# A change to a kernel

A Trainium2 kernel in raw Bass. Each change is traced through the code before it is run; then its result is given, and at the end why.

## The inputs

From the reference program:

~~~python
D_MODEL = 1024
BATCH = 1
SEQ = 256
DEPTH = 2
GRID_W = 64
CTX_LEN = 256
EPS = 1e-6
F_FLOOR = 1e-20
N_MOD = 6
HG_WIDTH = 512
HG_HEADS = 4
HG_DIM = HG_WIDTH // HG_HEADS
CHUNK = 16
SC_WIDTH = 512
SC_HALF = SC_WIDTH // 2
CONV_W = 3
IN_COLS = 5 * HG_WIDTH + 3 * SC_WIDTH
SPLITS = tuple(HG_WIDTH * i for i in range(1, 6)) + (5 * HG_WIDTH + SC_WIDTH, 5 * HG_WIDTH + 2 * SC_WIDTH)
PEER_HEADS = 8
PEER_QDIM = 256
PEER_HALF = PEER_QDIM // 2
N_KEYS = 128
N_EXPERTS = N_KEYS * N_KEYS
PEER_TOPK = 16
PEER_BLOCK = 128
N_MIXERS = 3
N_LAYERS_A = (DEPTH + 2) // N_MIXERS
N_LAYERS_B = (DEPTH + 1) // N_MIXERS
N_LAYERS_C = DEPTH // N_MIXERS
HEAD_DIM = 64
N_HEADS = D_MODEL // (2 * HEAD_DIM)
V_HEAD_DIM = 2 * HEAD_DIM
Q_BLOCK = 128
ROPE_THETA = 10000.0
D_FF = 4 * D_MODEL
HYENA_EMB_DIM = 33
HYENA_FILTER_ORDER = 64
HYENA_SHORT_WIDTH = 3
HYENA_DECAY_TARGET = 1e-2
HYENA_FAST_DECAY_PCT = 0.3
HYENA_SLOW_DECAY_PCT = 1.5
CONV_WIDTH = 31
NORM_EPS = 1e-6
LN_EPS = 1e-5
def setup_inputs(seed=0):
    out = dict(first_inputs(seed))
    for name, value in second_inputs(seed + 1).items():
        if name != "x":
            out[name + "_2"] = value
    return out
def setup_inputs(seed=0):
    import zlib
    import numpy as np
    out = dict(_drawn_inputs(seed))
    spreads = {}
    factors = {'ctx': 15.378,
     'c_ctx': 6.63,
     'norm_mlp_post_2': 2.872,
     'attn_lambda_2': 8.0,
     'attn_subln_2': 21.499,
     'hy_b_in_2': 4.31,
     'hy_b_short_2': 5.367,
     'hy_filt_freq_2': 3.697,
     'hy_b_out_2': 64.0,
     'norm_mix_pre_2': 2.779,
     'norm_mix_post_2': 2.839}
    for name, (base, spread) in spreads.items():
        noise = np.random.default_rng([zlib.crc32(name.encode()), seed]).standard_normal(out[name].shape)
        drawn = base * np.exp(spread * noise) if base else spread * noise
        out[name] = jnp.asarray(drawn.astype(out[name].dtype))
    for name, factor in factors.items():
        out[name] = (out[name] * factor).astype(out[name].dtype)
    return out
~~~

## The kernel

This version passes the check below. Parts that the changes do not touch are left out, as marked.

~~~python
from contextlib import ExitStack
import numpy as np
import concourse.bass as bass
from concourse import mybir
from concourse.alu_op_type import AluOpType as ALU
ACT = mybir.ActivationFunctionType
AX = mybir.AxisListType.X
F32 = mybir.dt.float32
U32 = mybir.dt.uint32
U8 = mybir.dt.uint8
P = 128
T = 256
NT = T // P
D = 1024
KT = D // P
CW = 512
GRID_W = 64
# ... lines 18 to 20 left out
PH, PK, TOPK = 8, 128, 16
NSEL = PH * TOPK
NEXP = PK * PK
# ... lines 24 to 26 left out
AH, AD = 8, 64
LAM_INIT = 0.8 - 0.6
FF = 4096
EMB, ORDER = 33, 64
GROUP = 4
NGRP = NSEL // GROUP
ALLGRP = NT * NGRP
# ... lines 34 to 37 left out
        self.eng, self.sem, self.n = eng, sem, 0
    def do(self, ins):
        self.n += 1
        ins.then_inc(self.sem, 1)
    def settle(self):
        self.eng.wait_ge(self.sem, self.n)
# ... lines 44 to 46 left out
def program(nc, A, out):
# ... lines 48 to 50 left out
    def sem(name):
        return ctx.enter_context(nc.semaphore(name))
    with ctx:
        ring = sb("ring", [P, 2, KT, CW])
        xs = sb("xs", [P, NT, D])
        cs = sb("cs", [P, NT, D])
# ... lines 57 to 66 left out
        iota16 = sb("iota16", [P, TOPK])
# ... lines 68 to 73 left out
        eps = sb("eps", [P, 1])
        ARENA = 27776
        arena = sb("arena", [P, ARENA])
        ps = ctx.enter_context(nc.psum_tensor("ps", [P, 8, 512], F32))
# ... lines 78 to 81 left out
            def take(self, *dims):
                n = int(np.prod(dims))
                flat = arena[:, self.at:self.at + n]
                self.at += n
                assert self.at <= ARENA, self.at
                if len(dims) == 1:
                    return flat
                names = "abcd"[:len(dims)]
                return flat.rearrange(f"p ({' '.join(names)}) -> p {' '.join(names)}",
                                      **{k: v for k, v in zip(names, dims)})
# ... lines 92 to 118 left out
        score_mm = sem("score_mm")
        score_out = sem("score_out")
        gate_sub = sem("gate_sub")
        gate_exp = sem("gate_exp")
        picks = sem("picks")
        pgate_in = sem("pgate_in")
        peer_out = sem("peer_out")
        idx_ready = sem("idx_ready")
        gathers_sent = sem("gathers_sent")
        u_full = [sem(f"u_full{s}") for s in range(GROUP)]
        v_full = [sem(f"v_full{s}") for s in range(2 * GROUP)]
        dot_done = sem("dot_done")
        gelu_done = sem("gelu_done")
        coef_ready = sem("coef_ready")
        axpy_done = sem("axpy_done")
# ... lines 134 to 139 left out
        s_bias = sem("s_bias")
        s_exp = sem("s_exp")
        a_ready = sem("a_ready")
        a_turned = sem("a_turned")
# ... lines 144 to 149 stand in the diff
        f_mm = sem("f_mm")
        f_arg = sem("f_arg")
        f_lin = sem("f_lin")
        f_red = sem("f_red")
# ... lines 154 to 211 left out
        X, C = 0, 1
        rows = {}
# ... lines 214 to 262 left out
        sc = a.take(2 * PH, PK)
        eqs = sc.rearrange("p j k -> p (j k)").rearrange("p (n a) -> p n a", a=TOPK)
        cand = a.take(PH, TOPK, TOPK)
        vals = a.take(PH, 2, TOPK)
        vidx = a.take(PH, 2, TOPK).bitcast(U32)
        vidx_f = a.take(PH, 2, TOPK)
        top = a.take(PH, TOPK)
        pos = a.take(PH, TOPK).bitcast(U32)
        pos2 = a.take(2, NSEL).bitcast(U32)
        pos_f = a.take(2, NSEL)
        sel = a.take(2, NSEL)
        eidx_f = a.take(NSEL)
        zsum = a.take(PH)
# ... lines 276 to 278 left out
        gates = a.take(2, NT, NSEL)
        eidx = a.take(2, NT, NSEL).bitcast(U32)
        ubuf = a.take(GROUP, D)
        vbuf = a.take(2 * GROUP, D)
        acc = a.take(D)
        dots = a.take(2 * GROUP)
        coef = a.take(2 * GROUP)
        u_idx = a.take(2, GROUP).bitcast(U32)
        v_idx = a.take(2, GROUP).bitcast(U32)
# ... lines 288 to 290 left out
        kT = a.take(AH, 2 * T)
        assert a.at <= MAIN
        qN, kxN = a.take(NT, D), a.take(NT, D)
        qT = a.take(AH, T)
        prob = a.take(2, 2, 2 * T)
        aT = a.take(2, 4, P)
        oN = a.take(NT, D)
        rope_tmp = a.take(D)
        cosT, sinT = a.take(NT, AD), a.take(NT, 2, 2, 16)
        subln = a.take(P)
# ... lines 301 to 306 stand in the diff
        yM = a.take(NT, D)
        a = Area()
        zT = a.take(24, T)
# ... lines 310 to 330 left out
        consts = [
# ... lines 332 to 335 left out
            (xs[:, :, :], A["x"].rearrange("(t p) d -> p t d", p=P)),
        ]
        N_CONSTS = len(consts)
        att_tabs = [
            (cosT, A["rope_cos"].rearrange("(t p) d -> p t d", p=P)),
            (sinT.rearrange("p t c x f -> p t (c x f)"), A["rope_sin"].rearrange("(t p) d -> p t d", p=P)),
            (subln, A["attn_subln"].partition_broadcast(P)),
# ... lines 343 to 354 left out
        N_HY_TABS = len(hy_tabs)
        block = ctx.enter_context(nc.Block())
        def run(*stages):
# ... lines 358 to 364 stand in the diff
            while g <= ALLGRP:
                plain = NGRP - g % NGRP if g % NGRP >= 2 else 0
                if more or plain < 2:
                    segment(p, g)
                    g += 1
                    due += rate[0]
                    while more and due >= rate[1]:
                        due -= rate[1]
                        more = next(pieces, pieces) is not pieces
                else:
                    n = plain // 2 * 2
                    segments(p, g, n)
                    g += n
            run(pieces)
# ... lines 379 to 382 left out
        def _(sp):
# ... lines 384 to 400 left out
            def modulation(l):
                L = L_mod[l]
                with sp.Fori(0, L.n // 2) as i:
                    for u in range(2):
                        chunk(L, i * 2 + u, i, u)
                        sp.wait_ge(mod_stored[u], i * 16 + 16 * (6 * l + 1))
                        sp.dma_start(mod_io[0:2, u, :], A["b_mod4"][l, bass.ds(i * (2 * CW) + u * CW, CW)].partition_broadcast(2)
                                     ).then_inc(bias_in[u], 16)
# ... lines 409 to 430 left out
            sp.dma_start(cs[:, :, :], A["ctx_2"].rearrange("(t p) d -> p t d", p=P)).then_inc(ctx2_in, 16)
# ... lines 432 to 456 left out
        def _(pe):
            pe.sem_inc(ring_done, 2)
# ... lines 459 to 494 left out
            def turn(name, src, ready, value):
                r = turn_no[name]
                for t in range(NT):
                    pe.wait_ge(ready, value(t))
                    if r:
                        pe.wait_ge(tr_out, 4 * r)
                    for half in range(2):
                        for j in range(4):
                            k = 4 * half + j
                            mm = pe.transpose(ps[:, 4 + 2 * t + half, j * P:(j + 1) * P],
                                              src[:, t, k * P:(k + 1) * P], ident[:, :])
                        mm.then_inc(tr_done, 1)
# ... lines 507 to 509 left out
            def modulation(l):
                L = L_mod[l]
                with pe.Fori(0, L.n // 2) as i:
                    for u in range(2):
                        s, e = enter(L, u, i, L.e0 + u), L.e0 + u
                        o = ps[0:2, 2 * (e % 2), :]
                        for k in range(KT):
                            mm = pe.matmul(o, condS[:, k, 2 * (l // 2):2 * (l // 2) + 2], ring[:, s, k, :],
                                           start=k == 0, stop=k == KT - 1)
                        mm.then_inc(ring_done, 1)
            def mixer(m):
                L = L_in[m]
                n = {0: 0, 1: 1, 3: 2}.get(m)
                def part(c, lo, hi):
# ... lines 524 to 537 left out
                def level(j):
                    pe.wait_ge(lev_ready, 9 * n + j + 1)
                    for h in range(HEADS):
                        cols = slice(h * P, (h + 1) * P)
# ... lines 542 to 602 left out
            def peer(p):
# ... lines 604 to 606 left out
                for t in range(NT):
                    if t:
                        pe.wait_ge(score_out, NT * p + t)
# ... lines 610 to 612 left out
                    mm.then_inc(score_mm, 1)
            def attention():
                for j in range(NT * AH):
                    h, t = j // NT, j % NT
                    b, par = 4 + 2 * (j % 2), j % 2
                    if j >= 2:
                        pe.wait_ge(s_exp, 2 * (j - 1))
                    for half in range(2):
                        ds_ = slice(half * AD, (half + 1) * AD)
                        mm = pe.matmul(ps[:, b + half, :], qT[ds_, h, t * P:(t + 1) * P], kT[ds_, h, :], start=True, stop=True)
# ... lines 623 to 625 left out
                attention_out(NT * AH - 1)
            def attention_out(j):
                h, par = j // NT, j % 2
                pe.wait_ge(a_ready, j + 1)
                for kt in range(4):
                    mm = pe.transpose(ps[:, par, kt * P:(kt + 1) * P], prob[:, par, 0, kt * P:(kt + 1) * P], ident[:, :])
                mm.then_inc(a_turned, 1)
# ... lines 633 to 638 stand in the diff
                mm.then_inc(ao_mm, 1)
            def mlp(i):
                turn_norm(f"n_m{i}")
                features(L_up[i], hT)
# ... lines 643 to 649 left out
            modulation(0)
            for j, name in enumerate(("c0", "x0")):
                turn_norm("n_" + name)
                mixer(j)
                turn_norm("p_" + name)
                peer(j)
            modulation(1)
            turn_norm("n_c1")
            mixer(2)
            modulation(2)
            modulation(3)
            turn_norm("n_x1")
            mixer(3)
            turn_norm("p_x1")
            peer(2)
            turn_norm("n_kv")
            tokens(L_kv, hT)
            turn("kc", kcN, bank_free, lambda t: L_kv.e0 + 2 + 2)
            wall_at(pe, 0)
            turn_norm("n_q")
            tokens(L_qkv, hT)
            turn("q", qN, heads_in, lambda t: t + 1)
# ... lines 672 to 678 stand in the diff
            mlp(0)
            wall_at(pe, 2)
            pe.wait_ge(tab_in, 16 * (N_ATT_TABS + N_HY_TABS))
            for j in range(3):
# ... lines 683 to 695 left out
            def spectrum(srcs, n):
                for part in range(2):
                    if n or part:
                        pe.wait_ge(k_out, 2 * n + part)
# ... lines 700 to 735 left out
        def _(act):
            st = Steps(act, act_step)
            roots = [0]
            def root(col):
                roots[0] += 1
                act.wait_ge(ms_ready, roots[0])
                act.activation(stat[:, col:col + NT], stat[:, col:col + NT], ACT.Sqrt, bias=eps[:, 0:1]).then_inc(root_ready, 1)
# ... lines 743 to 745 left out
            act.sem_inc(bank_free, 2)
            for s in range(2):
                act.sem_inc(mod_stored[s], 16)
# ... lines 749 to 757 left out
            def copy_tokens(L, c, dst):
                chunk_there(L, c)
                e = L.e0 + c
                act.activation(dst, ps[:, 2 * (e % 2):2 * (e % 2) + 2, :], ACT.Copy).then_inc(bank_free, 1)
            def turn(name, dst):
                r = turn_no[name]
                for q in range(4):
                    t, half = q // 2, q % 2
                    act.wait_ge(tr_done, 4 * r + q + 1)
                    act.activation(dst[:, 4 * half:4 * half + 4, t * P:(t + 1) * P],
                                   ps[:, 4 + q, :].rearrange("p (j t) -> p j t", j=4), ACT.Copy).then_inc(tr_out, 1)
            def norm_pieces(name):
                root(0)
                yield
                turn(name, hT)
                yield
            def modulation(l):
                L = L_mod[l]
                for c in range(L.n):
                    s = c % 2
                    act.wait_ge(bank_free, L.e0 + c + 3)
                    act.dma_start(mods[l, :, c * CW:(c + 1) * CW], mod_io[0:2, s, :]).then_inc(mod_stored[s], 16)
                    yield
            def mixer(m):
                L = L_in[m]
                for c, s, k in ((0, SF, KF), (1, SB, KB)):
                    chunk_there(L, c)
                    act.activation(s.rearrange("p h t -> p (h t)"), pair(L.e0 + c), ACT.Sigmoid)
                    act.activation(k.rearrange("p h t -> p (h t)"), pair(L.e0 + c), ACT.Sigmoid,
                                   scale=-1.0).then_inc(bank_free, 1)
                    yield
                if m == 2:
                    copy_tokens(L, 2, ivN)
                    yield
                else:
                    n = {0: 0, 1: 1, 3: 2}[m]
                    copy_features(L, 2, Q)
                    yield
                    copy_tokens(L, 3, ivN)
                    yield
                    yield
                    for c, dst, func in ((4, CG, ACT.Copy), (5, HV, ACT.Copy), (6, BG, ACT.Copy), (7, G, ACT.Silu)):
                        copy_features(L, c, dst, func)
                        yield
                        if c < 7:
                            yield
                    act.wait_ge(o_done, n + 1)
                    act.activation(OSQ.rearrange("p h t -> p (h t)"), ps[:, 4:6, :].rearrange("p a b -> p (a b)"),
                                   ACT.Square).then_inc(o_sq, 1)
                    yield
                    act.wait_ge(o_ms, n + 1)
                    act.activation(ORS.rearrange("p h t -> p (h t)"), ps[:, 6:8, :].rearrange("p a b -> p (a b)"),
                                   ACT.Sqrt, bias=eps[:, 0:1]).then_inc(o_root, 1)
                    yield
                if m in (0, 2):
                    k = m // 2
                    act.wait_ge(kr_turned, k + 1)
                    act.activation(KRN.rearrange("p d s h k -> p (d s) (h k)"), ps[:, 4:8, :], ACT.Copy).then_inc(kr_out, 1)
                    yield
                    act.wait_ge(st_done, k + 1)
                    act.activation(states[:, :, :, :].rearrange("p d h v -> p d (h v)"), ps[:, 4:6, :],
                                   ACT.Copy).then_inc(st_out, 1)
                    yield
                if m != 2:
                    yield
                    yield
            def peer_queries(p):
# ... lines 825 to 842 stand in the diff
                act.activation(coef[:, s], dots[:, s], ACT.Gelu).then_inc(gelu_done, 1)
            def segment(p, g):
                if g < ALLGRP:
                    gelu(ALLGRP * p, g)
            def segments(p, g, n):
                with act.Fori(0, n // 2) as i:
                    for u in range(2):
                        gelu(ALLGRP * p, g + u, i)
            def kv_pieces():
                for c, dst in enumerate((kcN[:, :, 0:CW], kcN[:, :, CW:D], vN[:, 0:NT, 0:CW], vN[:, 0:NT, CW:D])):
                    copy_tokens(L_kv, c, dst)
                    yield
                turn("kc", kT[:, :, 0:T])
                yield
            def attention():
                for j in range(NT * AH):
                    b, par = 4 + 2 * (j % 2), j % 2
# ... lines 860 to 862 left out
                    for half in range(2):
                        act.activation(prob[:, par, half, :], ps[:, b + half, :], ACT.Exp, scale=AD ** -0.5,
                                       bias=a_small[:, par, half:half + 1],
                                       accum_out=a_small[:, par, 2 + half:3 + half]).then_inc(s_exp, 1)
# ... lines 867 to 872 stand in the diff
                if j >= 2:
# ... lines 874 to 884 stand in the diff
                for c in range(8):
                    h = hidT[:, 4 * c:4 * c + 4, :]
                    copy_features(L, c, h, ACT.Relu)
                    act.wait_ge(bank_free, L.e0 + c + 3)
                    act.activation(h, h, ACT.Square).then_inc(hid, 1)
                L = L_down[i]
                for c in range(2):
                    act.wait_ge(ring_done, L.g0 + 4 * c + 3 + 3)
                    e = L.e0 + c
                    act.activation(yM[:, :, c * CW:(c + 1) * CW], ps[:, 2 * (e % 2):2 * (e % 2) + 2, :],
                                   ACT.Copy).then_inc(bank_free, 1)
                root(2)
# ... lines 897 to 908 stand in the diff
            for c, dst in enumerate((qN[:, :, 0:CW], qN[:, :, CW:D], kxN[:, :, 0:CW], kxN[:, :, CW:D],
                                     vN[:, NT:, 0:CW], vN[:, NT:, CW:D])):
                copy_tokens(L_qkv, c, dst)
            act.wait_ge(lam_sums, 2)
            act.activation(stat[:, 8:10], stat[:, 8:10], ACT.Exp).then_inc(lam_exps, 1)
            turn("q", qT)
            turn("kx", kT[:, :, T:2 * T])
            attention()
            turn("ao", hT)
# ... lines 918 to 925 left out
            for j in range(3):
                act.wait_ge(f_mm, j + 1)
                act.activation(f_x[0:ORDER, :], ps[0:ORDER, 4, 0:T], ACT.Identity, scale=f_b[0:ORDER, 3:4],
                               bias=f_b[0:ORDER, 4 + j:5 + j]).then_inc(f_lin, 1)
                act.wait_ge(f_red, j + 1)
                act.activation(f_hid[0:ORDER, :], f_x[0:ORDER, :], ACT.Sin).then_inc(f_sin, 1)
            def spectrum(dst, n):
                for part in range(2):
                    act.wait_ge(k_mm, 2 * n + part + 1)
                    act.activation(dst[:, part].rearrange("p t (c d) -> p (t c) d", c=2), ps[:, 4:8, :],
                                   ACT.Copy).then_inc(k_out, 1)
# ... lines 937 to 948 left out
            for q in range(4):
                act.wait_ge(tr_done, 4 * r + q + 1)
                act.activation(vNat[:, q // 2, (q % 2) * 512:(q % 2 + 1) * 512], ps[:, 4 + q, :], ACT.Copy).then_inc(tr_out, 1)
# ... lines 952 to 957 left out
        def _(dve):
            st = Steps(dve, dve_step)
            roots = [0]
            dve.sem_inc(axpy_done, 2 * GROUP)
            dve.sem_inc(dot_done, GROUP)
# ... lines 963 to 967 left out
            dve.tensor_tensor(lb[:, 1], lb[:, 1], oml[:, 0], ALU.subtract).then_inc(lam_sums, 1)
# ... lines 969 to 992 left out
            def norm(name, src):
# ... lines 994 to 1002 left out
                for t in range(NT):
                    dve.tensor_tensor(hN[:, t, :], hN[:, t, :], vec[:, SHIFT, :], ALU.add).then_inc(normed, 1)
                dve.wait_ge(normed, NT * (norm_no[name] + 1))
                dve.sem_inc(vec_used, 1)
            def norm_pieces(name, src):
                norm(name, src)
                yield
                yield
            def gated(name, L, dst, tmp):
                dve.wait_ge(vec_full, rows_in[name])
                for c in range(2):
                    cols = slice(c * CW, (c + 1) * CW)
# ... lines 1015 to 1028 left out
                dve.sem_inc(vec_used, 1)
                yield
            def post(name, y):
# ... lines 1032 to 1045 left out
                dve.sem_inc(vec_used, 1)
# ... lines 1047 to 1069 left out
            def mixer(m):
# ... lines 1071 to 1165 left out
                name, dst, tmp = (("r_c0", cs, hA), ("r_x0", xs, hB), None, ("r_x1", xs, hA))[m]
                yield from gated(name, L_out[m], dst, tmp)
            def top16(values, index, source, rows_):
                for j in rows_:
                    st.do(dve.max(values(j)[:, 0:8], source(j)))
                st.settle()
                for j in rows_:
                    st.do(dve.max_index(index(j)[:, 0:8], values(j)[:, 0:8], source(j)))
                st.settle()
                for j in rows_:
                    st.do(dve.match_replace(source(j), values(j)[:, 0:8], source(j), NEG))
                st.settle()
                for j in rows_:
                    st.do(dve.max(values(j)[:, 8:16], source(j)))
                st.settle()
                for j in rows_:
                    st.do(dve.max_index(index(j)[:, 8:16], values(j)[:, 8:16], source(j)))
                st.settle()
# ... lines 1184 to 1240 stand in the diff
                    col = (u % 2) * GROUP + s
                    dve.wait_ge(u_full[s], i * 32 + 16 * (K + u + 1))
                    dve.tensor_tensor_reduce(ubuf[:, s, :], ubuf[:, s, :], peer_buf[p][:, t, :], 1.0, 0.0, ALU.mult,
                                             ALU.add, dots[:, col:col + 1]).then_inc(dot_done, 1)
            def accumulate(p, t, K, u, i=0):
                grp = slice((u % 2) * GROUP, (u % 2 + 1) * GROUP)
                dve.wait_ge(gelu_done, i * 2 + (K + u + 1))
                first = u % NGRP == 0
                g0 = (u % NGRP) * GROUP
                col = slice(g0, g0 + GROUP) if isinstance(i, int) else bass.ds(i * (2 * GROUP) + g0, GROUP)
                dve.tensor_tensor(coef[:, grp], coef[:, grp], gates[:, p % 2, t, col], ALU.mult).then_inc(coef_ready, 1)
                dve.wait_ge(coef_ready, i * 2 + (K + u + 1))
                for s in range(GROUP):
                    v = (u % 2) * GROUP + s
                    dve.wait_ge(v_full[v], i * 16 + 16 * ((K + u) // 2 + 1))
                    dve.wait_ge(axpy_done, i * (2 * GROUP) + (GROUP * (K + u) + s + 2 * GROUP))
                    c = coef[:, v:v + 1]
                    if first and s == 0:
                        ins = dve.tensor_scalar(acc, vbuf[:, v, :], c, None, ALU.mult)
                    else:
                        ins = dve.scalar_tensor_tensor(acc, vbuf[:, v, :], c, acc, ALU.mult, ALU.add)
                    ins.then_inc(axpy_done, 1)
            def flush(p, t):
                dve.wait_ge(axpy_done, GROUP * (ALLGRP * p + NGRP * (t + 1)) + 2 * GROUP)
# ... lines 1265 to 1276 left out
            def segment(p, g):
                if g < ALLGRP:
                    dot_products(p, g // NGRP, ALLGRP * p, g)
                if g > 0:
                    accumulate(p, (g - 1) // NGRP, ALLGRP * p, g - 1)
                    if g % NGRP == 0:
                        flush(p, g // NGRP - 1)
            def segments(p, g, n):
                with dve.Fori(0, n // 2) as i:
                    for u in range(2):
                        dot_products(p, g // NGRP, ALLGRP * p, g + u, i)
                        accumulate(p, g // NGRP, ALLGRP * p, g + u - 1, i)
            def modulation(l):
                L = L_mod[l]
                for c in range(L.n):
                    e, s = L.e0 + c, c % 2
                    dve.wait_ge(ring_done, L.g0 + c + 3)
                    dve.wait_ge(bias_in[s], 16 * (6 * l + c // 2 + 1))
                    dve.tensor_tensor(mod_io[0:2, s, :], mod_io[0:2, s, :], ps[0:2, 2 * (e % 2), :], ALU.add).then_inc(bank_free, 1)
                    yield
            def kv_pieces():
# ... lines 1298 to 1312 stand in the diff
                ins = dve.scalar_tensor_tensor(xs[:, t, :], xs[:, t, :], stat[:, t:t + 1], vec[:, GAIN, :], ALU.mult, ALU.mult)
                if t < NT - 1:
                    st.do(ins)
            ins.then_inc(resid, 1)
            dve.wait_ge(resid, resid_no["final"] + 1)
            dve.sem_inc(vec_used, 1)
            wall_at(dve, 0)
            norm("n_q", xs)
            dve.wait_ge(tab_in, 16 * N_ATT_TABS)
            for j in range(2):
                ins = dve.tensor_tensor_reduce(lam_tmp[:, j, :], lam_in[:, 2 * j, :], lam_in[:, 2 * j + 1, :], 1.0, 0.0,
                                               ALU.mult, ALU.add, stat[:, 8 + j:9 + j])
# ... lines 1325 to 1327 left out
            st.do(dve.tensor_scalar(subln, subln, 1.0 - LAM_INIT, None, ALU.mult))
            for src, e in ((qN, L_qkv.e0 + 1), (kxN, L_qkv.e0 + 3)):
                dve.wait_ge(bank_free, e + 3)
                for t in range(NT):
                    v = src[:, t, :]
                    a4 = v.rearrange("p (h c x f) -> p h c x f", h=2 * AH, c=2, x=2)
                    o4 = rope_tmp.rearrange("p (h c x f) -> p h c x f", h=2 * AH, c=2, x=2)
                    for x in range(2):
                        st.do(dve.tensor_tensor(o4[:, :, :, x, :], a4[:, :, :, 1 - x, :],
                                                sinT[:, t, :, x, :].unsqueeze(1).to_broadcast([P, 2 * AH, 2, 16]), ALU.mult))
                    st.settle()
                    vh = v.rearrange("p (h d) -> p h d", d=AD)
                    st.do(dve.tensor_tensor(vh, vh, cosT[:, t, :].unsqueeze(1).to_broadcast([P, 2 * AH, AD]), ALU.mult))
                    st.settle()
                    dve.tensor_tensor(v, v, rope_tmp, ALU.add).then_inc(heads_in, 1)
                    dve.wait_ge(heads_in, (0 if src is qN else NT) + t + 1)
            dve.wait_ge(lam_exps, 2)
            st.do(dve.tensor_tensor(stat[:, 10:11], stat[:, 8:9], stat[:, 9:10], ALU.subtract))
            st.settle()
            st.do(dve.tensor_scalar(stat[:, 10:11], stat[:, 10:11], -1.0, -LAM_INIT, ALU.mult, ALU.add))
# ... lines 1348 to 1359 stand in the diff
                st.do(dve.tensor_reduce(a_small[:, par, 0:2], ps[:, b:b + 2, :], AX, ALU.max))
                st.settle()
                dve.tensor_scalar(a_small[:, par, 0:2], a_small[:, par, 0:2], -AD ** -0.5, None, ALU.mult).then_inc(s_bias, 1)
# ... lines 1363 to 1365 left out
                st.do(dve.reciprocal(a_small[:, par, 2:4], a_small[:, par, 2:4]))
                st.settle()
                st.do(dve.tensor_scalar(a_small[:, par, 3:4], a_small[:, par, 3:4], stat[:, 10:11], None, ALU.mult))
                st.do(dve.tensor_scalar(prob[:, par, 0, :], prob[:, par, 0, :], a_small[:, par, 2:3], None, ALU.mult))
                st.settle()
# ... lines 1371 to 1376 stand in the diff
            def mlp(i):
                norm(f"n_m{i}", xs)
                dve.wait_ge(bank_free, L_down[i].e0 + 2 + 2)
# ... lines 1380 to 1384 left out
            hi = float(np.float32(TWO_PI))
            lo = float(np.float32(TWO_PI - np.float64(np.float32(TWO_PI))))
            fx, fn = f_x[0:ORDER, :], f_n[0:ORDER, :]
            for j in range(3):
                dve.wait_ge(f_lin, j + 1)
                st.do(dve.tensor_scalar(fn, fx, 1.0 / TWO_PI, ROUND, ALU.mult, ALU.add))
                st.settle()
                st.do(dve.tensor_scalar(fn, fn, ROUND, None, ALU.subtract))
                st.settle()
                st.do(dve.scalar_tensor_tensor(fx, fn, -hi, fx, ALU.mult, ALU.add))
                st.settle()
                st.do(dve.scalar_tensor_tensor(fx, fn, -lo, fx, ALU.mult, ALU.add))
                st.settle()
                dve.tensor_scalar(fx, fx, -float(np.float32(np.pi)), float(np.float32(np.pi)), ALU.max, ALU.min).then_inc(f_red, 1)
# ... lines 1399 to 1441 left out
            dve.tensor_tensor(Yf[:, 1], Yf[:, 1], ytmp, ALU.subtract).then_inc(y_freq, 1)
# ... lines 1443 to 1449 left out
            for c in range(2):
                cols = slice(c * CW, (c + 1) * CW)
                e = L_hout.e0 + c
                dve.wait_ge(ring_done, L_hout.g0 + c + 3)
                for t in range(NT):
                    ins = dve.tensor_tensor(yH[:, t, cols], ps[:, 2 * (e % 2) + t, :], vec[:, SHIFT, cols], ALU.add)
# ... lines 1456 to 1464 left out
        def _(pool):
# ... lines 1466 to 1468 left out
            def rows(buf, s0, table, numbers, full):
                for s in range(GROUP):
                    at = bass.IndirectOffsetOnAxis(ap=numbers[:, s:s + 1], axis=0)
                    pool.indirect_dma_start(buf[:, s0 + s, :], None, table, at).then_inc(full[s0 + s], 16)
            def gathers(p):
                if p:
# ... lines 1475 to 1498 stand in the diff
                gathers(p)
            for s in range(2):
                pool.wait_ge(mod_stored[s], 16 * 13)
# ... lines 1502 to 1511 left out
            pool.dma_start(out.rearrange("b (t p) d -> p (b t) d", p=P), xs[:, :, :]).then_inc(stored, 16)
            pool.wait_ge(stored, 16)
def tables():
    f32 = np.float32
    c = {"ident": np.eye(P, dtype=f32), "mean_mat": np.full((P, P), 1.0 / P, f32)}
    c["eps"] = np.full((P, 1), EPS, f32)
# ... lines 1518 to 1524 left out
    c["iota16"] = np.tile(np.arange(TOPK, dtype=f32), (P, 1))
    inv = f32(10000.0) ** (-np.arange(16, dtype=f32) / f32(16))
    pos = np.stack([np.arange(T) // GRID_W, np.arange(T) % GRID_W], 1).astype(f32)
# ... lines 1528 to 1579 left out
    arrays, A = {}, {}
# ... lines 1581 to 1583 left out
        A[name] = nc.dram_tensor("in_" + name, v.shape, mybir.dt.from_np(v.dtype), kind="ExternalInput").ap()
# ... lines 1585 to 1588 left out
~~~

## The check

Each version is built for the chip and then run in the instruction-level simulator with its race detector on. The run must end, and the outputs must be finite and agree with the reference within bounds. A version can fail by a data race, a semaphore race, a deadlock, NaN or inf, wrong values, a read of memory that it has not written, or a refusal by the build. The simulator fills memory that was never written with NaN and refuses most reads of bytes that still belong to an earlier tile. The race detector takes semaphore waits and drains, with what follows from them, as order. Queue order serves between TensorE's matmuls and transposes, except in the row-tile case below; on another engine it does not order a compute instruction's write after an earlier compute instruction's read, whatever the distance. It also counts as data races, when nothing orders them, two engines on one PSUM bank and 32-partition quadrant, reads included; two matmuls from different row tiles of one tiling mode into one bank and quadrant; and two Pool instructions in which different Q7 cores both read or both write the same 16 partitions, the cores being counted from each operand's start partition. A wait on an engine's compute instruction covers its earlier compute instructions. Most reads of SBUF or PSUM bytes last written under another tensor's name are refused, padding included.

## Change 1, to the kernel above

~~~diff
--- before.py
+++ after.py
@@ -144,6 +144,7 @@
         a_out = sem("a_out")
         ao_mm = sem("ao_mm")
         ao_sq = sem("ao_sq")
+        ao_root = sem("ao_root")
         ao_norm = sem("ao_norm")
         y_out = sem("y_out")
         hid = sem("hid")
@@ -301,6 +302,7 @@
         lam_in = a.take(4, AD)
         lam_tmp = a.take(2, AD)
         a_small = a.take(2, 8)
+        ao_ms = a.take(NT * AH)
         yA = oN
         a = Area()
         hidT = a.take(FF // P, T)
@@ -358,7 +360,9 @@
             for stage in stages:
                 for _ in stage:
                     pass
-        RATE = (4, 3), (1, 1), (1, 2)
+        PARTS = 4
+        HQ, NQ = PH // PARTS, NSEL // PARTS
+        RATE = (6, 5), (4, 3), (1, 1)
         def weave(p, rate, segment, segments, *stages):
             pieces = (x for stage in stages for x in stage)
             more, g, due = True, 0, 0
@@ -633,6 +637,7 @@
                 pe.wait_ge(a_out, j + 1)
                 if j >= 2:
                     pe.wait_ge(ao_norm, j - 1)
+                    pe.wait_ge(ao_sq, j - 1)
                 for kt in range(4):
                     mm = pe.matmul(ps[:, 2 + par, 0:P], aT[:, par, kt, :], vN[:, kt, h * P:(h + 1) * P],
                                    start=kt == 0, stop=kt == 3)
@@ -672,7 +677,7 @@
             turn("kx", kxN, heads_in, lambda t: NT + t + 1)
             pe.wait_ge(tr_out, 4 * (turn_no["kx"] + 1))
             attention()
-            turn("ao", oN, ao_norm, lambda t: NT * AH)
+            turn("ao", oN, ao_norm, lambda t: NT * AH + t + 1)
             pe.wait_ge(tr_out, 4 * (turn_no["ao"] + 1))
             tokens(L_ao, hT)
             wall_at(pe, 1)
@@ -825,18 +830,24 @@
                 for c in range(4):
                     copy_features(L_wq[p], c, qrT[:, 4 * c:4 * c + 4, :])
                     yield
-            def peer_tile(p, t):
-                act.wait_ge(score_mm, NT * p + t + 1)
-                if t:
-                    act.wait_ge(picks, NT * p + t)
-                act.activation(sc.rearrange("p j k -> p (j k)"), ps[:, 4:8, :].rearrange("p a b -> p (a b)"),
-                               ACT.Copy).then_inc(score_out, 1)
-                for _ in range(8):
-                    yield
-                act.wait_ge(gate_sub, NT * p + t + 1)
-                act.activation(top, top, ACT.Exp).then_inc(gate_exp, 1)
-                for _ in range(5):
-                    yield
+            def peer_part(p, n):
+                t, q = n // PARTS, n % PARTS
+                if q == 0:
+                    act.wait_ge(score_mm, NT * p + t + 1)
+                    if t:
+                        act.wait_ge(picks, PARTS * (NT * p + t))
+                    act.activation(sc.rearrange("p j k -> p (j k)"), ps[:, 4:8, :].rearrange("p a b -> p (a b)"),
+                                   ACT.Copy).then_inc(score_out, 1)
+                yield
+                yield
+                act.wait_ge(gate_sub, PARTS * NT * p + n + 1)
+                h = slice(q * HQ, (q + 1) * HQ)
+                act.activation(top[:, h, :], top[:, h, :], ACT.Exp).then_inc(gate_exp, 1)
+                yield
+                yield
+                yield
+            def peer_parts(p):
+                return [peer_part(p, n) for n in range(1, NT * PARTS)]
             def gelu(K, u, i=0):
                 s = slice((u % 2) * GROUP, (u % 2 + 1) * GROUP)
                 act.wait_ge(dot_done, i * (2 * GROUP) + (GROUP * (K + u + 1) + GROUP))
@@ -867,6 +878,8 @@
                     if j >= 1:
                         attention_out(j - 1)
                 attention_out(NT * AH - 1)
+                act.wait_ge(ao_sq, NT * AH)
+                act.activation(ao_ms, ao_ms, ACT.Sqrt, scale=1.0 / P, bias=eps[:, 0:1]).then_inc(ao_root, 1)
             def attention_out(j):
                 par = j % 2
                 act.wait_ge(a_turned, j + 1)
@@ -874,11 +887,8 @@
                     act.wait_ge(ao_mm, j - 1)
                 act.activation(aT[:, par].rearrange("p a b -> p (a b)"), ps[:, par, :], ACT.Copy).then_inc(a_out, 1)
                 act.wait_ge(ao_mm, j + 1)
-                st.do(act.activation(rope_tmp[:, par * P:(par + 1) * P], ps[:, 2 + par, 0:P], ACT.Square,
-                                     accum_out=a_small[:, par, 4:5]))
-                st.settle()
-                act.activation(a_small[:, par, 4:5], a_small[:, par, 4:5], ACT.Sqrt, scale=1.0 / P,
-                               bias=eps[:, 0:1]).then_inc(ao_sq, 1)
+                act.activation(rope_tmp[:, par * P:(par + 1) * P], ps[:, 2 + par, 0:P], ACT.Square,
+                               accum_out=ao_ms[:, j:j + 1]).then_inc(ao_sq, 1)
             def mlp(i):
                 turn_norm(f"n_m{i}")
                 L = L_up[i]
@@ -897,12 +907,12 @@
             act.wait_ge(lam_sums, 1)
             act.activation(lb[:, :, :, :], lb[:, :, :, :], ACT.Exp).then_inc(lam_exps, 1)
             run(modulation(0))
-            run(norm_pieces("n_c0"), mixer(0), norm_pieces("p_c0"), peer_queries(0), peer_tile(0, 0))
-            weave(0, RATE[0], segment, segments, peer_tile(0, 1), norm_pieces("n_x0"), mixer(1), norm_pieces("p_x0"),
-                  peer_queries(1), peer_tile(1, 0), peer_tile(1, 1), modulation(1))
-            weave(1, RATE[1], segment, segments, norm_pieces("n_c1"), mixer(2), modulation(2), modulation(3))
-            run(norm_pieces("n_x1"), mixer(3), norm_pieces("p_x1"), peer_queries(2), peer_tile(2, 0))
-            weave(2, RATE[2], segment, segments, peer_tile(2, 1), norm_pieces("n_kv"), kv_pieces())
+            run(norm_pieces("n_c0"), mixer(0), norm_pieces("p_c0"), peer_queries(0), peer_part(0, 0))
+            weave(0, RATE[0], segment, segments, *peer_parts(0), norm_pieces("n_x0"), mixer(1), norm_pieces("p_x0"),
+                  peer_queries(1), peer_part(1, 0))
+            weave(1, RATE[1], segment, segments, *peer_parts(1), modulation(1), norm_pieces("n_c1"), mixer(2), modulation(2), modulation(3))
+            run(norm_pieces("n_x1"), mixer(3), norm_pieces("p_x1"), peer_queries(2), peer_part(2, 0))
+            weave(2, RATE[2], segment, segments, *peer_parts(2), norm_pieces("n_kv"), kv_pieces())
             root(0)
             wall_at(act, 0)
             turn_norm("n_q")
@@ -1184,57 +1194,59 @@
             def peer_queries(p):
                 for _ in range(4):
                     yield
-            def peer_tile(p, t):
-                l, par = p // 2, p % 2
-                dve.wait_ge(score_out, NT * p + t + 1)
-                for part in range(4):
-                    top16(lambda j: vals[:, j // 2, j % 2, :], lambda j: vidx[:, j // 2, j % 2, :],
-                          lambda j: sc[:, j, :], range(part * PH // 2, (part + 1) * PH // 2))
-                    yield
-                st.do(dve.tensor_copy(vidx_f, vidx))
-                st.do(dve.tensor_tensor(cand, vals[:, :, 0, :].unsqueeze(3).to_broadcast([P, PH, TOPK, TOPK]),
-                                        vals[:, :, 1, :].unsqueeze(2).to_broadcast([P, PH, TOPK, TOPK]), ALU.add))
+            def peer_part(p, n):
+                l, par, t, q = p // 2, p % 2, n // PARTS, n % PARTS
+                h = slice(q * HQ, (q + 1) * HQ)
+                r = slice(q * NQ, (q + 1) * NQ)
+                if q == 0:
+                    dve.wait_ge(score_out, NT * p + t + 1)
+                top16(lambda j: vals[:, j // 2, j % 2, :], lambda j: vidx[:, j // 2, j % 2, :],
+                      lambda j: sc[:, j, :], range(2 * q * HQ, 2 * (q + 1) * HQ))
+                yield
+                st.do(dve.tensor_copy(vidx_f[:, h], vidx[:, h]))
+                st.do(dve.tensor_tensor(cand[:, h], vals[:, h, 0, :].unsqueeze(3).to_broadcast([P, HQ, TOPK, TOPK]),
+                                        vals[:, h, 1, :].unsqueeze(2).to_broadcast([P, HQ, TOPK, TOPK]), ALU.add))
                 st.settle()
                 candr = cand.rearrange("p h a b -> p h (a b)")
-                for part in range(4):
-                    top16(lambda j: top[:, j, :], lambda j: pos[:, j, :], lambda j: candr[:, j, :],
-                          range(part * PH // 4, (part + 1) * PH // 4))
-                    yield
-                z = zsum.unsqueeze(2).to_broadcast([P, PH, TOPK])
-                st.do(dve.tensor_copy(zsum, top[:, :, 0]))
-                st.settle()
-                dve.tensor_tensor(top, top, z, ALU.subtract).then_inc(gate_sub, 1)
-                posr = pos.rearrange("p h k -> p (h k)")
-                st.do(dve.tensor_scalar(pos2[:, 0, :], posr, 4, None, ALU.logical_shift_right))
-                st.do(dve.tensor_scalar(pos2[:, 1, :], posr, TOPK - 1, None, ALU.bitwise_and))
-                st.settle()
-                st.do(dve.tensor_copy(pos_f, pos2))
-                st.settle()
+                top16(lambda j: top[:, j, :], lambda j: pos[:, j, :], lambda j: candr[:, j, :], range(q * HQ, (q + 1) * HQ))
+                yield
+                z = zsum[:, h].unsqueeze(2).to_broadcast([P, HQ, TOPK])
+                st.do(dve.tensor_copy(zsum[:, h], top[:, h, 0]))
+                st.settle()
+                dve.tensor_tensor(top[:, h], top[:, h], z, ALU.subtract).then_inc(gate_sub, 1)
+                posr = pos.rearrange("p h k -> p (h k)")[:, r]
+                st.do(dve.tensor_scalar(pos2[:, 0, r], posr, 4, None, ALU.logical_shift_right))
+                st.do(dve.tensor_scalar(pos2[:, 1, r], posr, TOPK - 1, None, ALU.bitwise_and))
+                st.settle()
+                st.do(dve.tensor_copy(pos_f[:, :, r], pos2[:, :, r]))
+                st.settle()
+                eq = eqs[:, r, :]
+                eq4 = eq.rearrange("p (h k) a -> p h k a", h=HQ)
                 for half in range(2):
-                    st.do(dve.tensor_tensor(eqs, pos_f[:, half, :].unsqueeze(2).to_broadcast([P, NSEL, TOPK]),
-                                            iota16[:, :].unsqueeze(1).to_broadcast([P, NSEL, TOPK]), ALU.is_equal))
+                    st.do(dve.tensor_tensor(eq, pos_f[:, half, r].unsqueeze(2).to_broadcast([P, NQ, TOPK]),
+                                            iota16[:, :].unsqueeze(1).to_broadcast([P, NQ, TOPK]), ALU.is_equal))
                     st.settle()
-                    yield
-                    eq4 = eqs.rearrange("p (h k) a -> p h k a", h=PH)
-                    st.do(dve.tensor_tensor(eq4, eq4, vidx_f[:, :, half, :].unsqueeze(2).to_broadcast([P, PH, TOPK, TOPK]),
+                    st.do(dve.tensor_tensor(eq4, eq4, vidx_f[:, h, half, :].unsqueeze(2).to_broadcast([P, HQ, TOPK, TOPK]),
                                             ALU.mult))
                     st.settle()
-                    st.do(dve.reduce_sum(sel[:, half, :], eqs, AX))
+                    st.do(dve.reduce_sum(sel[:, half, r], eq, AX))
                     st.settle()
                     yield
-                st.do(dve.tensor_scalar(eidx_f, sel[:, 0, :], float(PK), float(l * NEXP), ALU.mult, ALU.add))
-                st.settle()
-                st.do(dve.tensor_tensor(eidx_f, eidx_f, sel[:, 1, :], ALU.add))
-                st.settle()
-                st.do(dve.tensor_copy(eidx[:, par, t, :], eidx_f))
-                dve.wait_ge(gate_exp, NT * p + t + 1)
-                st.do(dve.reduce_sum(zsum, top, AX))
-                st.settle()
-                st.do(dve.reciprocal(zsum, zsum))
-                st.settle()
-                dve.tensor_tensor(gates[:, par, t, :].rearrange("p (h k) -> p h k", h=PH), top, z, ALU.mult).then_inc(picks, 1)
-                dve.wait_ge(picks, NT * p + t + 1)
-                yield
+                st.do(dve.tensor_scalar(eidx_f[:, r], sel[:, 0, r], float(PK), float(l * NEXP), ALU.mult, ALU.add))
+                st.settle()
+                st.do(dve.tensor_tensor(eidx_f[:, r], eidx_f[:, r], sel[:, 1, r], ALU.add))
+                st.settle()
+                st.do(dve.tensor_copy(eidx[:, par, t, r], eidx_f[:, r]))
+                dve.wait_ge(gate_exp, PARTS * NT * p + n + 1)
+                st.do(dve.reduce_sum(zsum[:, h], top[:, h], AX))
+                st.settle()
+                st.do(dve.reciprocal(zsum[:, h], zsum[:, h]))
+                st.settle()
+                dve.tensor_tensor(gates[:, par, t, r].rearrange("p (h k) -> p h k", h=HQ), top[:, h], z, ALU.mult).then_inc(picks, 1)
+                dve.wait_ge(picks, PARTS * NT * p + n + 1)
+                yield
+            def peer_parts(p):
+                return [peer_part(p, n) for n in range(1, NT * PARTS)]
             peer_buf, peer_dst = (hA, hB, hA), (cs, xs, xs)
             def dot_products(p, t, K, u, i=0):
                 for s in range(GROUP):
@@ -1298,15 +1310,15 @@
                 for _ in range(5):
                     yield
             run(modulation(0))
-            run(norm_pieces("n_c0", cs), mixer(0), norm_pieces("p_c0", cs), peer_queries(0), peer_tile(0, 0))
-            weave(0, RATE[0], segment, segments, peer_tile(0, 1), norm_pieces("n_x0", xs), mixer(1), norm_pieces("p_x0", xs),
-                  peer_queries(1), peer_tile(1, 0), peer_tile(1, 1), modulation(1))
-            weave(1, RATE[1], segment, segments, norm_pieces("n_c1", cs), mixer(2), modulation(2), modulation(3))
-            run(norm_pieces("n_x1", xs), mixer(3), norm_pieces("p_x1", xs), peer_queries(2), peer_tile(2, 0))
+            run(norm_pieces("n_c0", cs), mixer(0), norm_pieces("p_c0", cs), peer_queries(0), peer_part(0, 0))
+            weave(0, RATE[0], segment, segments, *peer_parts(0), norm_pieces("n_x0", xs), mixer(1), norm_pieces("p_x0", xs),
+                  peer_queries(1), peer_part(1, 0))
+            weave(1, RATE[1], segment, segments, *peer_parts(1), modulation(1), norm_pieces("n_c1", cs), mixer(2), modulation(2), modulation(3))
+            run(norm_pieces("n_x1", xs), mixer(3), norm_pieces("p_x1", xs), peer_queries(2), peer_part(2, 0))
             def context_pieces():
                 dve.wait_ge(ctx2_in, 16)
                 yield from norm_pieces("n_kv", cs)
-            weave(2, RATE[2], segment, segments, peer_tile(2, 1), context_pieces(), kv_pieces())
+            weave(2, RATE[2], segment, segments, *peer_parts(2), context_pieces(), kv_pieces())
             rms(xs, 0, hA)
             dve.wait_ge(vec_full, rows_in["final"])
             for t in range(NT):
@@ -1348,12 +1360,8 @@
             st.settle()
             def attention_out(j):
                 h, t, par = j // NT, j % NT, j % 2
-                dve.wait_ge(ao_sq, j + 1)
-                r = a_small[:, par, 4:5]
-                st.do(dve.reciprocal(r, r))
-                st.settle()
-                dve.scalar_tensor_tensor(oN[:, t, h * P:(h + 1) * P], ps[:, 2 + par, 0:P], r, subln, ALU.mult,
-                                         ALU.mult).then_inc(ao_norm, 1)
+                dve.wait_ge(ao_mm, j + 1)
+                dve.tensor_tensor(oN[:, t, h * P:(h + 1) * P], ps[:, 2 + par, 0:P], subln, ALU.mult).then_inc(ao_norm, 1)
             for j in range(NT * AH):
                 b, par = 4 + 2 * (j % 2), j % 2
                 dve.wait_ge(s_mm, j + 1)
@@ -1371,6 +1379,14 @@
                 dve.scalar_tensor_tensor(prob[:, par, 0, :], prob[:, par, 1, :], a_small[:, par, 3:4], prob[:, par, 0, :],
                                          ALU.mult, ALU.add).then_inc(a_ready, 1)
             attention_out(NT * AH - 1)
+            dve.wait_ge(ao_root, 1)
+            st.do(dve.reciprocal(ao_ms, ao_ms))
+            st.settle()
+            dve.wait_ge(ao_norm, NT * AH)
+            for t in range(NT):
+                o = oN[:, t, :].rearrange("p (h d) -> p h d", h=AH)
+                r = ao_ms.rearrange("p (h t) -> p t h", t=NT)[:, t, :].unsqueeze(2).to_broadcast([P, AH, P])
+                dve.tensor_tensor(o, o, r, ALU.mult).then_inc(ao_norm, 1)
             dve.wait_ge(bank_free, L_ao.e0 + 2 + 2)
             post("o_0", yA)
             wall_at(dve, 1)
@@ -1475,24 +1491,25 @@
                     pool.wait_ge(peer_out, p)
                 pool.dma_start(pgate[:, :], PEER_GATE[p].partition_broadcast(P)).then_inc(pgate_in, 16)
                 for t in range(NT):
-                    pool.wait_ge(picks, NT * p + t + 1)
-                    K = ALLGRP * p + NGRP * t
-                    with pool.Fori(0, NGRP // 2) as i:
-                        for u in range(2):
-                            cols = bass.ds(i * (2 * GROUP) + u * GROUP, GROUP)
-                            n = GROUP * (K + u)
-                            pool.wait_ge(dot_done, i * (2 * GROUP) + (n + GROUP))
-                            pool.sem_inc(gathers_sent, 1)
-                            pool.tensor_copy(u_idx[:, u, :], eidx[:, p % 2, t, cols]).then_inc(idx_ready, 1)
-                            pool.wait_ge(idx_ready, i * 4 + (2 * (K + u) + 1))
-                            pool.sem_inc(gathers_sent, 1)
-                            rows(ubuf, 0, A["peer_u"], u_idx[:, u, :], u_full)
-                            pool.wait_ge(axpy_done, i * (2 * GROUP) + (n + GROUP))
-                            pool.sem_inc(gathers_sent, 1)
-                            pool.tensor_copy(v_idx[:, u, :], eidx[:, p % 2, t, cols]).then_inc(idx_ready, 1)
-                            pool.wait_ge(idx_ready, i * 4 + (2 * (K + u) + 2))
-                            pool.sem_inc(gathers_sent, 1)
-                            rows(vbuf, u * GROUP, A["peer_v"], v_idx[:, u, :], v_full)
+                    for q in range(PARTS):
+                        pool.wait_ge(picks, PARTS * (NT * p + t) + q + 1)
+                        K = ALLGRP * p + NGRP * t + q * (NGRP // PARTS)
+                        with pool.Fori(0, NGRP // PARTS // 2) as i:
+                            for u in range(2):
+                                cols = bass.ds(i * (2 * GROUP) + (q * NQ + u * GROUP), GROUP)
+                                n = GROUP * (K + u)
+                                pool.wait_ge(dot_done, i * (2 * GROUP) + (n + GROUP))
+                                pool.sem_inc(gathers_sent, 1)
+                                pool.tensor_copy(u_idx[:, u, :], eidx[:, p % 2, t, cols]).then_inc(idx_ready, 1)
+                                pool.wait_ge(idx_ready, i * 4 + (2 * (K + u) + 1))
+                                pool.sem_inc(gathers_sent, 1)
+                                rows(ubuf, 0, A["peer_u"], u_idx[:, u, :], u_full)
+                                pool.wait_ge(axpy_done, i * (2 * GROUP) + (n + GROUP))
+                                pool.sem_inc(gathers_sent, 1)
+                                pool.tensor_copy(v_idx[:, u, :], eidx[:, p % 2, t, cols]).then_inc(idx_ready, 1)
+                                pool.wait_ge(idx_ready, i * 4 + (2 * (K + u) + 2))
+                                pool.sem_inc(gathers_sent, 1)
+                                rows(vbuf, u * GROUP, A["peer_v"], v_idx[:, u, :], v_full)
             for s in range(2):
                 pool.wait_ge(mod_stored[s], 16 * 7)
             for p in range(2):
~~~

### Trace

1. Hunks in diff order.
   - New semaphore `ao_root`.
   - New `ao_ms`, 16 fp32 per partition in the arena.
   - `PARTS` 4, `HQ` 2, `NQ` 32, and new `RATE` values.
   - PE: added wait `ao_sq >= j - 1` before the matmul into bank `2 + par`.
   - PE: the `ao` turn waits for `ao_norm` 17 and 18.
   - ACT: `peer_tile` becomes `peer_part`; semaphores `picks`, `gate_sub`, `gate_exp`.
   - ACT attention: one Sqrt over `ao_ms` at the end; Square writes `ao_ms[:, j:j+1]` and increments `ao_sq`.
   - ACT and DVE: weave lists changed, with `modulation(1)` moved to weave 1.
   - DVE: peer selection split into quarters.
   - DVE attention: `attention_out` waits for `ao_mm` instead of `ao_sq`, and a normalising pass is added at the end.
   - Pool: gathers loop over `q`.

2. Space of `ao_ms`. From `qN` on, the takes are 4096 + 2048 + 2048 + 1024 + 2048 + 1024 + 128 + 128 + 128 + 256 + 128 + 16 = 13072 elements, and `ao_ms` makes 13088. The start lies at or below `MAIN`, whose value is left out. The growth is 64 bytes per partition. The printed lines show no overflow.

3. Does `eqs` overwrite scores that a later part still needs? `eqs` aliases `sc`. Part q uses `eqs[:, 32q:32q+32, :]`, elements 512q to 512q+511. `top16` of part q reads rows `4q` to `4q+3` of 128 elements, which is the same range. Part 0 destroys elements 0..511, and part 1 starts at 512. The next tile's ACT copy into `sc` waits for `picks >= PARTS * (NT * p + t)`: for p=0, t=1 that is 4, the end of part 3. Closed.

4. Shapes of a part. `cand[:, h]` is [P,2,16,16] with both sources broadcast to that. `eq` is [P,32,16], and `eq4` with h=2 is [P,2,16,16]. `sel[:, half, r]` takes 32 sums. The slices fit.

5. Does `zsum` get rewritten before the subtraction has read it? The subtraction increments `gate_sub`, ACT waits for it, and the exp increments `gate_exp`. DVE waits for `gate_exp >= 4*2*p + n + 1` before `reduce_sum(zsum[:, h], ...)`. For p=0, n=1 both waits are for 2; for p=2, n=7 both are for 24. That chain orders the write.

6. Can the weave starve the gathers? A part has five yields on both engines. On DVE, piece 3 raises `gate_sub`, and piece 5 waits for `gate_exp` and raises `picks`. On ACT, piece 3 waits for `gate_sub` and runs the exp. Segment 8n needs part n, which ends at piece 5n. At rate 6/5, 9 pieces have run before segment 8 (5 needed), 38 before segment 32 (20 needed), and all 64 before segment 56 (35 needed). Rates 4/3 and 1/1 give 10 and 8 pieces before segment 8. The pieces arrive in time.

7. Pool counts. For p=0, t=0, q=0, `K` is 0 and the trips i=0..3 cover groups 0..7. For q=1, `K` is 8 and cols start at 32. For p=2, t=1, q=3, `K` is 128 + 32 + 24 = 184, and its last group is 191. The last column slice is 24 + 96 + 4 = 124 to 128. The `idx_ready` terms remain 2(K+u)+1 and +2 plus 4i. The `eidx` copy precedes `picks` with a settle between, and quarters are disjoint columns, so a later quarter's write does not touch those being gathered.

8. `modulation(1)` in weave 1. PE issues `modulation(1)` after `peer(1)` and before `turn_norm("n_c1")`. The new DVE and ACT order puts it after `peer_parts(1)` and before `n_c1`. PE's t=1 score needs only the score copy of tile (1,0), which ends weave 0. `peer(1)` reads `hB` and the gathers of `p < 2` wait only for `mod_stored` 16*7, so nothing printed needs `modulation(1)` earlier. The order agrees.

9. Attention, PE side. For j=2 PE waits for `ao_norm >= 1` and `ao_sq >= 1`, so both readers of bank 2 from j=0 are done before it is rewritten. The matmul side is covered for both readers.

10. Are the two readers of bank `2 + par` ordered with each other? ACT runs `act.wait_ge(ao_mm, j + 1)` and then `activation(rope_tmp[...], ps[:, 2 + par, 0:P], ACT.Square, ...)`. DVE runs `dve.wait_ge(ao_mm, j + 1)` and then `tensor_tensor(oN[...], ps[:, 2 + par, 0:P], subln, ALU.mult)`. The removed line was `dve.wait_ge(ao_sq, j + 1)`, which put the DVE read after ACT's Square. The same matmul increment now releases both.

11. Can another chain supply the order? Take j=15, bank 3. On ACT, `attention_out(15)` follows the exps of j=15 and waits for `a_turned` 16 and `ao_mm` 14, then 16. On DVE, the final `attention_out(NT * AH - 1)` comes right after the `a_ready` instruction and waits for `ao_mm` 16. DVE's wait for `ao_root` comes only after that read. ACT waits for no `ao_norm` before its Square. PE's matmul precedes both reads. So neither DVE before ACT nor ACT before DVE is implied for j=15, and the left-out lines 1363 to 1365 lie inside the loop, before `a_ready` 16, so they cannot order ACT's later Square. Both reads cover all 128 partitions, hence every quadrant of bank 3.

12. The Trainium skill's PSUM page states that two engines on one bank and quadrant at once collide, reads against reads included, and that ScalarE with VectorE is such a pair. The check counts this as a data race as well.

13. Remaining places. `ao_ms` columns are written by 16 Squares, and the Sqrt waits for `ao_sq` 16. DVE waits for `ao_root` before the reciprocal, settles, and waits for `ao_norm` 16 before scaling `oN`. The `h t` view matches `j = 2h + t`. PE then waits for 17 and 18. Moving `r` outside the sum gives the same value algebraically, and `eps` stays under the root.

14. Weighing. The peer quarters, gather counts, weave order and final normalisation hold on the printed lines. The unordered ACT and DVE reads of banks 2 and 3 follow from the removed `ao_sq` wait, depend on no hidden line at j=15, and block nothing, so no hang should come first. The forecast is a data race reported as a PSUM bank conflict in the attention stage.

Verdict before the run: it fails with a data race (chance of passing: 4 in 100).

### Result

The version failed with a data race.

~~~text
PsumBankConflict: PSUM bank conflict (core 0): Activation READ(ps) and the earlier DVE READ(ps) both use PSUM bank 2, partitions 0-31, and nothing orders them: the earlier instruction is DVE instruction #4292 and engine Activation is only synchronized with DVE instructions through #4291.
Prior Instruction I-12001 : DVE TensorTensor wait:S[ao_mm]>=1 out=[dt.float32@arena_set+19456:[[27776, 128], [1, 128]]] in=[dt.float32@ps_set+1024:[[4096, 128], [1, 128]], dt.float32@arena_set+22784:[[27776, 128], [1, 128]]] op=AluOpType.mult  update:S[ao_norm]++1
Current Instruction I-4874 : ACT Activation wait:S[ao_mm]>=1 out=[dt.float32@arena_set+21504:[[27776, 128], [1, 128]], dt.float32@arena_set+23312:[[27776, 128], [1, 1]]] in=[dt.float32@ps_set+1024:[[4096, 128], [1, 128]], 0, 1, 0] func=ActivationFunctionType.Square  update:S[ao_sq]++1
~~~

## Trying a fix

Step 10 of the trace found this, and the message shows it at j=0: `ps_set+1024` is bank 2, read by Activation's Square I-4874 and DVE's I-12001, both released by `ao_mm` 1. Restoring DVE's `ao_sq` wait orders the reads and keeps the deferred root.

~~~diff
--- before.py
+++ after.py
@@ -1361,5 +1361,5 @@
             def attention_out(j):
                 h, t, par = j // NT, j % NT, j % 2
-                dve.wait_ge(ao_mm, j + 1)
+                dve.wait_ge(ao_sq, j + 1)
                 dve.tensor_tensor(oN[:, t, h * P:(h + 1) * P], ps[:, 2 + par, 0:P], subln, ALU.mult).then_inc(ao_norm, 1)
             for j in range(NT * AH):
~~~

Square j waits for `ao_mm` j + 1 and raises `ao_sq` to j + 1, so the DVE read follows both the matmul and the Square, for every j and both banks. ACT's Squares wait for no `ao_norm` of the same j, so no cycle forms. PE's two waits still guard each bank's rewrite, and counts and space stay unchanged. The run had not yet finished the final scaling or compared values; those paths look sound, which leaves a modest risk. Chance of passing: 90 in 100.

The patched version passed the check.

The pass confirms that ACT's Square and DVE's read of bank `2 + par` are now ordered, and that the later scaling and the values hold in the simulator; the patched version was not run on a chip. The patch cures the fault. It gives up only the overlap of the two reads, which the shared bank rules out. PE's `pe.wait_ge(ao_sq, j - 1)` stays, though `ao_norm >= j - 1` now implies it.

## Why change 1 failed

The deciding rule, in the check and on the Trainium skill's PSUM page, is that two engines on one bank and quadrant need an order, reads included. Before the change `ao_sq` rose only after Square and Sqrt, so the DVE wait on it protected both reads.

A chip would be harmed when the reads overlap: they raise `PSUM_COLLISION` and mostly return wrong data. Overlap in this kernel is likely, since one increment releases both; not run.

The trace in hindsight. The forecast was right, and by the real cause. Steps 10 and 11 decided it: step 10 found the lost `ao_sq` order, and step 11 excluded another chain at j = 15.

Step 2 left the arena start open because `MAIN` is not printed. The message settles it: `ao_ms` starts at 23312 and its 16 elements end at 23328, below 27776. The sum of 13072 recounts correctly. Step 8 rested partly on left-out lines. The patched version keeps the peer quarters, weave order, gather counts and final normalisation, so its pass supports steps 3 to 8 and 13 in the simulator. One phrase of step 13 is wrong: `r` is not moved outside a sum. It multiplies each element, and only the order of the products with `r` and `subln` changes.

To carry over. When a change lets a second engine wait on the matmul instead of on the first reader, check whether both readers use the same PSUM bank and quadrant. Making the next matmul wait for both readers does not order them with each other.
